# A change to a kernel

A Trainium2 kernel in raw Bass. Each change is traced through the code before it is run; then its result is given, and at the end why.

## The inputs

From the reference program:

~~~python
D_MODEL = 2048
BATCH = 1
SEQ = 256
DEPTH = 1
ATTN_WIDTH = D_MODEL // 2
ATTN_HEAD_DIM = 128
N_ATTN_HEADS = ATTN_WIDTH // ATTN_HEAD_DIM
SSM_WIDTH = D_MODEL - ATTN_WIDTH
SSM_HEAD_DIM = 64
N_SSM_HEADS = SSM_WIDTH // SSM_HEAD_DIM
N_SSM_GROUPS = 2
SSM_HEADS_PER_GROUP = N_SSM_HEADS // N_SSM_GROUPS
D_STATE = 128
SSM_CONV = 4
SSM_CHUNK = 256
SSM_CONV_CH = SSM_WIDTH + 2 * N_SSM_GROUPS * D_STATE
MOBA_BLOCK = 256
MOBA_TOPK = 3
MOBA_Q_CHUNK = 32
REL_BUCKETS = 32
REL_MAX_DIST = 128
FFN_DIM = 5632
FFN_CONV = 3
IN_COLS = 3 * ATTN_WIDTH + 2 * SSM_WIDTH + 2 * N_SSM_GROUPS * D_STATE + N_SSM_HEADS
EPS = 1e-6
GRID_W = 64
MEM_LEN = 256
NA_HEADS = 8
NA_HEAD_DIM = 128
NA_WIDTH = NA_HEADS * NA_HEAD_DIM
NA_ROWS_MAX = 8
NA_COLS = 16
MLA_HEADS = 8
MLA_Q_RANK = 512
MLA_KV_RANK = 256
MLA_NOPE_DIM = 128
MLA_ROPE_DIM = 64
MLA_V_DIM = 128
MLA_QK_DIM = MLA_NOPE_DIM + MLA_ROPE_DIM
MLA_WIDTH = MLA_HEADS * MLA_V_DIM
ROPE_THETA = 10000.0
Q_BLOCK = 128
X_HEADS = 4
def setup_inputs(seed=0):
    out = dict(first_inputs(seed))
    for name, value in second_inputs(seed + 1).items():
        if name != "x":
            out[name + "_2"] = value
    return out
def setup_inputs(seed=0):
    import zlib
    import numpy as np
    out = dict(_drawn_inputs(seed))
    spreads = {}
    factors = {'norm_mix_g': 2.761,
     'conv_ssm_b': 8.0,
     'd_skip': 4.111,
     'ssm_norm_g': 3.47,
     'norm_ffn_g': 3.278,
     'conv_ffn_b': 8.0,
     'ln_mix_2': 2.926,
     'q_norm_2': 8.0,
     'kv_norm_2': 4.916,
     'na_out_norm_2': 5.122,
     'mla_out_norm_2': 5.479,
     'ln_mem_2': 8.0,
     'mem_norm_2': 8.0,
     'ln_ffn_2': 5.037,
     'final_norm_2': 2.789}
    for name, (base, spread) in spreads.items():
        noise = np.random.default_rng([zlib.crc32(name.encode()), seed]).standard_normal(out[name].shape)
        drawn = base * np.exp(spread * noise) if base else spread * noise
        out[name] = __import__('jax').numpy.asarray(drawn.astype(out[name].dtype))
    for name, factor in factors.items():
        out[name] = (out[name] * factor).astype(out[name].dtype)
    return out
~~~

## The kernel

This version passes the check below. Parts that the changes do not touch are left out, as marked.

~~~python
from contextlib import ExitStack
import numpy as np
import concourse.bass as bass
from concourse import mybir
F32 = mybir.dt.float32
F32R = mybir.dt.float32r
I32 = mybir.dt.int32
ALU = mybir.AluOpType
ACT = mybir.ActivationFunctionType
AX_X = mybir.AxisListType.X
P = 128
D = 2048
S = 256
# ... lines 14 to 20 left out
SLOTS = 4
# ... lines 22 to 36 left out
H0 = {k: 2 * v for k, v in T0.items()}
# ... lines 38 to 40 left out
G0, _g = {}, 0
for _name, _n in GROUPS:
    G0[_name] = _g
# ... lines 44 to 97 left out
def block_program(nc, stream, ada, xT, memT, vecs, consts, onehot, relb, rpb_dram, out, rel_dram,
                  k_dram, v_dram):
    ctx = ExitStack()
    with ctx:
        def sb(name, shape, dt=F32):
            return ctx.enter_context(nc.sbuf_tensor(name, shape, dt))
        def sem(name):
            return ctx.enter_context(nc.semaphore(name))
        raw = sb("raw", [P, RAW, TILE])
# ... lines 107 to 114 stand in the diff
        vec = sb("vec", [P, NVEC])
        con = sb("con", [P, NCONST])
        ones = sb("ones", [P, P])
        mod = sb("mod", [P, 6, 16])
        small = sb("small", [P, 64])
        stage_v = sb("stage_v", [P, 1024])
        dts = sb("dts", [P, 12, 32])
# ... lines 122 to 135 left out
        sq = work[:, 0:2048].rearrange("p (r n) -> p r n", r=2)
        tmp = work[:, 2048:4096].rearrange("p (r n) -> p r n", r=2)
        bias = work[:, 0:1024].rearrange("p (r n) -> p r n", r=2)
        logit = work[:, 1024:2048].rearrange("p (r n) -> p r n", r=2)
        prob = work[:, 2048:3072].rearrange("p (r n) -> p r n", r=2)
        probT = work[:, 3072:4096].rearrange("p (r n) -> p r n", r=2)
        conv = work[:, 0:2048].rearrange("p (r c t) -> p r c t", r=2, t=S)
        mix_m = work[:, 768:1536].rearrange("p (r n) -> p r n", r=2)
        seg_in = work[:, 1536:2304].rearrange("p (r n) -> p r n", r=2)
        gram = work[:, 2304:3072].rearrange("p (g n) -> p g n", g=2)
        ps = ctx.enter_context(nc.psum_tensor("ps", [P, 8, 512], F32))
        tab_row = stage_v[0:8, 0:REL]
        def xtok(t, lo, n):
            half, at = lo // 512, lo % 512
            return stage_v[:, lo:lo + n] if t == 0 else v_r[:, half, 512 + at:512 + at + n]
        scratch = arena[:, 14336:15360]
        row_a, row_b, row_c = rstd[:, 0:S], rstd[:, S:2 * S], rstd[:, 2 * S:3 * S]
# ... lines 153 to 159 left out
        def over_chunks(row, n):
            return row.unsqueeze(1).broadcast_to([P, n, S])
# ... lines 162 to 183 left out
        half_used = sem("half_used")
        evac = [sem("evac0"), sem("evac1")]
# ... lines 186 to 209 left out
        rot_ready, rot_done = sem("rot_ready"), sem("rot_done")
        out_ready, s_out = sem("out_ready"), sem("s_out")
        sq2_ready, sq2_done = sem("sq2_ready"), sem("sq2_done")
        r_ready, r_summed, row_ready = sem("r_ready"), sem("r_summed"), sem("row_ready")
        tok_ps, tok_ready = sem("tok_ps"), sem("tok_ready")
# ... lines 215 to 220 stand in the diff
        def const(name, a=0, b=None):
            width = dict(CONST)[name]
# ... lines 223 to 228 stand in the diff
            return ps[:, 4 + 2 * c:6 + 2 * c, :].rearrange("p b (c t) -> p (b c) t", t=S)
        def ada_slot(i):
            if i < 2:
                return ada_ring[:, i]
            return arena[:, 8192 + 1024 * (i - 2):8192 + 1024 * (i - 1)]
        def head_out(u, chunks):
            if chunks == 1:
                return ps[:, 6 + u % 2:7 + u % 2, 0:S]
            return acc(u)[:, 0:chunks, :]
# ... lines 238 to 243 left out
        def _(sp):
            def stream_tile(t, first=False, i=None, step=4):
                if not first:
                    sp.wait_ge(lo_ready, 2 * t - 2 * RAW + 2 if i is None else i * 2 * step + (2 * t - 2 * RAW + 2))
                sp.dma_start(raw[:, t % RAW], stream[t if i is None else i * step + t])\
# ... lines 249 to 300 left out
            stream_tiles(165, T0["down"] + 6)
            stream_tiles(T0["down"] + 6, T0["win2"])
# ... lines 303 to 307 left out
            stream_tiles(T0["gu"] + 6, TILES)
# ... lines 309 to 313 left out
        def _(pool):
            pool.memset(ones[:, :], 1.0).then_inc(ones_ready, 1)
            def low_part(h, i=None):
                pool.wait_ge(hi_ready, h + 1 if i is None else i * 8 + (h + 1))
# ... lines 318 to 325 left out
        def _(act):
            def hi(h, base):
# ... lines 328 to 330 left out
                act.wait_ge(raw_landed[tile_slot], count if h is None else h * 2 + count)
                if h is not None or base >= SLOTS:
                    act.wait_ge(half_used, n - SLOTS + 1)
                act.copy(w_hi[:, base % 4],
                         raw[:, tile_slot, (base % 2) * HALF:(base % 2 + 1) * HALF]).then_inc(hi_ready, 1)
            def his(base, n, h=None):
                for i in range(n):
                    hi(h, base + i)
            def group_done(halves):
                act.wait_ge(half_used, halves)
# ... lines 341 to 350 left out
            def operand(name, q, at, free):
                k = tmp_before(name) + q
                act.wait_ge(tmp_ready, k + 1)
                act.wait_ge(half_used, free)
                act.copy(a_hi[:, at:at + 4, :], tmp_of(k)).then_inc(ah_ready, 1)
# ... lines 356 to 383 left out
            def copies(u):
                act.wait_ge(pt_ready, u + 1)
                act.copy(probT[:, u % 2, :], ps[:, 6 + u % 2, :]).then_inc(pt_copied, 1)
            def head_operand(u, queries, at, gain, free):
# ... lines 388 to 390 left out
                act.wait_ge(half_used, free)
                act.activation(a_hi[:, at, :], o, ACT.Copy, scale=gain).then_inc(ah_ready, 1)
# ... lines 393 to 414 left out
            def slice_out(n):
                if n:
                    act.wait_ge(ada_summed, n)
                for p in range(2):
                    act.wait_ge(ada_used, 32 * n + 31 + p)
                    act.copy(ada_acc[:, p * 1024:(p + 1) * 1024], ada_part(p)).then_inc(acc_out, 1)
# ... lines 421 to 484 left out
            def conv_silu(G, dst, par):
                act.wait_ge(evac[G % 2], G // 2 + 1)
                act.activation(dst, conv[:, par], ACT.Silu).then_inc(silu_ready, 1)
# ... lines 488 to 499 left out
            for j in range(2):
# ... lines 501 to 504 left out
                act.activation(z_r[:, 4 * j:4 * j + 4, :], acc(G), ACT.Silu).then_inc(evac[G % 2], 1)
# ... lines 506 to 511 left out
            def qkv_out(g):
                G = G0["qkv"] + g
                group_done(hq + 8 * g + 8)
                if g < 4:
                    act.copy(region(0, 16)[:, 4 * g:4 * g + 4, :], acc(G)).then_inc(evac[G % 2], 1)
                else:
                    j = g - 4
                    act.copy(v_r[:, :, 512 * j:512 * j + 512], acc_tok(G)).then_inc(evac[G % 2], 1)
            def mixs_high(q):
                act.wait_ge(y_scaled, q + 1)
                act.wait_ge(half_used, hq + 46 + 2 * q)
                act.copy(a_hi[:, 8 + 4 * q:12 + 4 * q, :], z_r[:, 4 * q:4 * q + 4, :]).then_inc(ah_ready, 1)
# ... lines 524 to 541 left out
            for tt in range(2):
                for hf in range(2):
                    act.wait_ge(xt_ready, 2 * tt + hf + 1)
                    act.copy(xtok(tt, hf * 512, 512), ps[:, 4 + 2 * tt + hf, :]).then_inc(xt_copied, 1)
# ... lines 546 to 576 left out
            def residual_ready(name):
                def wait(q):
                    if name in ("down", "down2") and q >= 2:
                        act.wait_ge(evac_b, 2 * (name == "down2") + q - 1)
# ... lines 581 to 584 left out
            ha, hu = H0["wa"], H0["up"]
# ... lines 586 to 597 left out
            for p in range(8):
                act.wait_ge(fs_ready, p + 1)
                act.wait_ge(half_used, hu)
                for j in range(2):
                    c = 2 * p + j
                    ins = act.activation(a_hi[:, c, :], ffn_pair(p)[:, j, :], ACT.Identity, bias=mod[:, 4, c:c + 1])
                ins.then_inc(fh_ready, 1)
            his(hu + 4, 4)
# ... lines 606 to 622 stand in the diff
            def down(name, between):
                base = H0[name]
                def hidden_there(n):
                    if name == "down":
                        act.wait_ge(hid_ready, 2 * n)
                    else:
                        for G in (G0["gu"] + 2 * n - 2, G0["gu"] + 2 * n - 1):
                            act.wait_ge(evac[G % 2], G // 2 + 1)
                for n in range(2):
                    hidden_there(n + 1)
                    act.wait_ge(half_used, base - 6 + 2 * n)
                    hidden_high(n)
                his(base + 4, 4)
                for n in range(2, 22):
                    if n <= 10:
                        hidden_there(n + 1)
                    act.wait_ge(half_used, base + 4 * (n - 1))
                    hidden_high(n)
                    his(base + 4 * n, 4)
                    between(n)
# ... lines 643 to 647 left out
            def fin_operand(q, free):
                residual_ready("down")(q)
# ... lines 650 to 690 left out
            def side(i):
# ... lines 692 to 694 left out
                if i == 2:
                    act.wait_ge(tmp_ready, t_qkv + 1)
                    act.wait_ge(half_used, hw2 + 58)
                    act.copy(a_hi[:, 8:12, :], ckv_r[:, 0:4, :]).then_inc(ah_ready, 1)
                if i == 3:
                    act.wait_ge(tmp_ready, t_qkv + 2)
                    act.wait_ge(half_used, hw2 + 59)
                    act.copy(a_hi[:, 12:14, :], ckv_r[:, 4:6, :]).then_inc(ah_ready, 1)
# ... lines 703 to 761 left out
            def copies_x(u):
                act.wait_ge(pt_ready, u + 1)
                act.copy(probT[:, u % 2, :], ps[:, 5, :]).then_inc(pt_copied, 1)
            def xo_high(q, src):
                act.wait_ge(half_used, hx + 26 + 2 * q)
                act.copy(a_hi[:, 4 * q:4 * q + 4, :], src).then_inc(ah_ready, 1)
            for x in range(4):
                h0 = hx + 8 * x + 8
# ... lines 770 to 776 left out
                his(h0 + 6, 2)
# ... lines 778 to 780 left out
                his(h0 + 8, 1)
                act.wait_ge(o_ready, u + 1)
                if x < 2:
                    act.copy(qx_r[:, 4 * x:4 * x + 4, :], x_out()).then_inc(o_evac, 1)
                else:
                    xo_high(x, x_out())
                his(h0 + 9, 2)
            ho, hg = H0["xo"], H0["gu"]
# ... lines 789 to 800 left out
            his(hg, 2)
            operand("lnffn", 2, 8, ho + 30)
            his(hg + 2, 2)
            ffn_gain(3)
            operand("lnffn", 3, 12, ho + 32)
            his(hg + 4, 2)
            square2(K0["lnffn"] + 2, res_quad(2))
            his(hg + 6, 1)
            square2(K0["lnffn"] + 3, res_quad(3))
            his(hg + 7, 5)
            def gate_silu(par, g, i=None):
# ... lines 812 to 826 stand in the diff
            def fin2_between(n):
                if n in (14, 17):
                    fin2_square((n - 14) // 3)
            down("down2", fin2_between)
            fin2_square(2)
            fin2_square(3)
        @block.tensor
        def _(pe):
            def wait_half(h, i=None, step=0):
                pe.wait_ge(lo_ready, h + 1 if i is None else i * step + (h + 1))
            def half_T(h, out4, c0, first, last, chunks=4, inc=True):
                for k in range(2):
                    for f in range(chunks):
                        w = slice(k * 512 + f * P, k * 512 + (f + 1) * P)
                        o = out4[:, f, :]
                        pe.matmul(o, w_hi[:, h % SLOTS, w], a_hi[:, c0 + k, :], start=first and k == 0 and f % 2 == 0,
                                  stop=False, skip_group_check=True)
                        pe.matmul(o, w_hi[:, h % SLOTS, w], a_lo[:, c0 + k, :], start=False, stop=False,
                                  skip_group_check=True)
# ... lines 846 to 851 stand in the diff
                        w = slice(k * 512, k * 512 + width)
                        a = slice(t * P, (t + 1) * P)
                        pe.matmul(out2[:, t, 0:width], a_hi[:, c0 + k, a], w_hi[:, h % SLOTS, w],
                                  start=first and k == 0, stop=False, skip_group_check=True)
                        pe.matmul(out2[:, t, 0:width], a_lo[:, c0 + k, a], w_hi[:, h % SLOTS, w],
                                  start=False, stop=False, skip_group_check=True)
                        mm = pe.matmul(out2[:, t, 0:width], a_hi[:, c0 + k, a], w_lo[:, h % SLOTS, w],
                                       start=False, stop=last and k == 1, skip_group_check=True)
                mm.then_inc(half_used, 1)
            def al_quad(k):
                pe.wait_ge(al_ready, k)
            def group(kind, G, h0, al=None, i=None, chunks=4):
                n = G // 2
                pe.wait_ge(evac[G % 2], n if i is None else i + n) if (i is not None or n) else None
                for s in range(8):
                    wait_half(h0 + s, i, 16)
                    if al is not None and s % 2 == 0:
                        al_quad(al + s // 2 + 1)
                    if kind == "T":
                        half_T(h0 + s, acc(G), 2 * s, s == 0, s == 7, chunks)
                    else:
                        half_N(h0 + s, acc_tok(G), 2 * s, s == 0, s == 7)
            def groups(kind, name, a, b, al=None):
                G, h = G0[name], H0[name]
                if al is not None:
                    group(kind, G + a, h + 8 * a, al)
                    a += 1
                if (b - a) // 2 >= 2:
                    n = (b - a) // 2
                    with pe.Fori(0, n) as i:
                        group(kind, G + a, h + 8 * a, i=i)
                        group(kind, G + a + 1, h + 8 * a + 8, i=i)
                    a += 2 * n
                for g in range(a, b):
                    group(kind, G + g, h + 8 * g)
            def half_of(kind, name, n, per=8, c0=0, al=None):
                g, s = n // per, n % per
                G, h = G0[name] + g, H0[name] + n
                if s == 0:
                    pe.wait_ge(evac[G % 2], G // 2)
                wait_half(h)
                if al is not None and s % 2 == 0:
                    al_quad(al + s // 2 + 1)
                if kind == "T":
                    half_T(h, acc(G), c0 + 2 * s, s == 0, s == per - 1)
                else:
                    half_N(h, acc_tok(G), c0 + 2 * s, s == 0, s == per - 1)
            def ada_sum(s, bank=7):
                if s < 3:
                    pe.wait_ge(acc_out, 2 * s + 2)
                else:
                    pe.wait_ge(ada_used, 32 * (s + 1))
                if s:
                    pe.wait_ge(mod_ready, s)
                for c in range(16):
                    mm = pe.matmul(ps[:, bank, c:c + 1], ada_acc[:, c * P:(c + 1) * P], ones[:, 0:1],
                                   start=True, stop=True, skip_group_check=True)
                mm.then_inc(ada_summed, 1)
            def row_sums(name, *sums_):
                pe.wait_ge(r_ready, NORM[name])
                for o, parts in sums_:
                    for k, r in enumerate(parts):
                        mm = pe.matmul(o, ones[:, :], r, start=k == 0, stop=k == len(parts) - 1,
                                       skip_group_check=True)
                mm.then_inc(r_summed, 1)
            def transposed(src, o):
                for t in range(2):
                    mm = pe.transpose(o[:, t * P:(t + 1) * P], src[:, t * P:(t + 1) * P], ident)
                mm.then_inc(tok_ps, 1)
# ... lines 921 to 944 left out
            groups("T", "xs", 0, 2, al=al_before("mix"))
# ... lines 946 to 949 left out
            for t in range(2):
                for k in range(16):
# ... lines 952 to 954 left out
                    pe.matmul(o, a_hi[:, k, a], w_hi[:, h % 4, w], start=k == 0, stop=False,
                              skip_group_check=True)
                    pe.matmul(o, a_lo[:, k, a], w_hi[:, h % 4, w], start=False, stop=False,
                              skip_group_check=True)
                    mm = pe.matmul(o, a_hi[:, k, a], w_lo[:, h % SLOTS, w], start=False, stop=k == 15,
                                   skip_group_check=True)
            mm.then_inc(half_used, 2)
            groups("T", "bz", 0, 3)
# ... lines 963 to 975 left out
            for t in range(2):
                for hf in range(2):
                    for c in range(4):
                        mm = pe.transpose(ps[:, 4 + 2 * t + hf, c * P:(c + 1) * P],
                                          xs_r[:, 4 * hf + c, t * P:(t + 1) * P], ident)
                    mm.then_inc(xt_ready, 1)
# ... lines 982 to 984 left out
            for g in range(2):
                pe.matmul(ps[:, 4 + g, 0:S], bc_r[:, g, 0:P], bc_r[:, 2 + g, :], start=True, stop=True,
                          skip_group_check=True)
                pe.matmul(ps[:, 4 + g, S:S + P], bc_r[:, g, P:S], bc_r[:, 2 + g, P:S], start=True,
                          stop=True, skip_group_check=True).then_inc(gram_ready, 1)
            tri, after = const("tri"), const("after")
            def segment(h):
# ... lines 992 to 999 left out
                pe.matmul(o[:, P:S], ones[:, :], r[:, S:S + P], start=False, stop=True,
                          skip_group_check=True)
                pe.matmul(o[:, S:S + P], after, r[:, S:S + P], start=True, stop=True,
                          skip_group_check=True).then_inc(seg_summed, 1)
            def state_out(h):
# ... lines 1005 to 1014 left out
                pe.matmul(o[:, P:S], xtok(1, h * 64, 64), m[:, S:S + P], start=False, stop=True,
                          skip_group_check=True).then_inc(y_ready, 1)
# ... lines 1017 to 1029 left out
            def scores(u):
# ... lines 1031 to 1037 left out
                for qt in range(2):
                    o = ps[:, 4 + u % 2, qt * S:(qt + 1) * S]
                    a = slice(qt * P, (qt + 1) * P)
                    if u < 16:
                        mm = pe.matmul(o, q_r[:, h, a], k_r[:, h, :], start=True, stop=True, skip_group_check=True)
                    else:
                        lo = 64 * (h % 2)
                        pe.matmul(o, qn_r[:, h, a], kn_r[:, h, :], start=True, stop=False, skip_group_check=True)
                        mm = pe.matmul(o, ckv_r[lo:lo + 64, h // 2, a], ckv_r[lo:lo + 64, 6, :], start=False,
                                       stop=True, skip_group_check=True)
                mm.then_inc(s_ready, 1)
# ... lines 1049 to 1051 left out
            def turn(u):
# ... lines 1053 to 1056 left out
                for kt in range(2):
                    for qt in range(2):
                        mm = pe.transpose(ps[:, 6 + u % 2, kt * S + qt * P:kt * S + (qt + 1) * P],
                                          prob[:, u % 2, qt * S + kt * P:qt * S + (kt + 1) * P], ident)
                mm.then_inc(pt_ready, 1)
            def values(u):
# ... lines 1063 to 1068 left out
                for kt in range(2):
                    mm = pe.matmul(o, v[:, kt, h * P:(h + 1) * P], probT[:, u % 2, kt * S:(kt + 1) * S],
                                   start=kt == 0, stop=kt == 1, skip_group_check=True)
                mm.then_inc(o_ready, 1)
# ... lines 1073 to 1091 left out
            for n in range(16):
                if n == 12:
                    pe.wait_ge(al_ready, moba_at(7) + 1)
                    ada_sum(4)
                if n < 4:
                    al_quad(moba_at(2 * n + 1) + 1)
                half_of("T", "wa", n, 4, 0)
            pe.wait_ge(row_ready, 2)
            pe.wait_ge(r_ready, NORM["ffn"])
            for k in range(3):
                pe.matmul(ps[:, 4, 0:S], ones[:, :], early(k), start=k == 0, stop=False, skip_group_check=True)
            for p in range(2):
                if p:
                    pe.wait_ge(sq2_ready, K0["ffn"] + 4)
                else:
                    pe.wait_ge(last_sq, 1)
                for j in range(2 * p, 2 * p + 2):
                    mm = pe.matmul(ps[:, 4, 0:S], ones[:, :], sq2(K0["ffn"] + 3)[:, j, :], start=False, stop=j == 3,
                                   skip_group_check=True)
# ... lines 1111 to 1120 stand in the diff
                def step(half, n, i, first, last):
                    par = n % 2
                    base_n = base + 4 * n
                    pe.wait_ge(hl_ready, hs0 + n + 1 if i is None else i * 2 + (hs0 + n + 1))
                    for s in range(4):
                        cg, kp = s // 2, s % 2
                        if first and kp == 0 and half == 0:
                            pe.wait_ge(evac[sets[cg]], (G + cg) // 2)
                        if first and s == 0 and half == 1:
                            pe.wait_ge(mod_ready, len(ADA_ORDER))
                        wait_half(base_n + s, i, 8)
                        half_T(base_n + s, outs[half][cg], par * 4 + 2 * kp, first and kp == 0,
                               last and kp == 1)
# ... lines 1134 to 1143 stand in the diff
                G, h = win2_group(g), H0["win2"] + n
                if s == 0:
                    pe.wait_ge(evac[G % 2], G // 2)
                wait_half(h)
                if g == 0 and s % 2 == 0:
                    al_quad(al_before("lnmix") + s // 2 + 1)
                c0 = (2 * s + 8) % 16
                if g < 6:
                    half_T(h, acc(G), c0, s == 0, s == 7, 3 if g == 1 else 4)
                else:
                    half_N(h, acc_tok(G), c0, s == 0, s == 7)
            def rotate(name, G, chunks):
                pe.wait_ge(evac[G % 2], G // 2)
                for j, c in enumerate(chunks):
                    mm = pe.matmul(acc(G)[:, j, :], const("rot"), ckv_r[:, c, :], start=True, stop=True,
                                   skip_group_check=True)
                mm.then_inc(rot_ready, 1)
# ... lines 1161 to 1167 left out
            transposed(row_a, ps[:, 7, 0:S])
# ... lines 1169 to 1251 left out
            def scores_x(u):
# ... lines 1253 to 1256 left out
                for qt in range(2):
                    for c in range(4):
                        mm = pe.matmul(ps[:, 4, qt * S:(qt + 1) * S], qx_r[:, 4 * x + c, qt * P:(qt + 1) * P],
                                       kx_r[:, 4 * x + c, :], start=c == 0, stop=c == 3, skip_group_check=True)
                mm.then_inc(s_ready, 1)
            def turn_x(u):
                pe.wait_ge(p_ready, u + 1)
                pe.wait_ge(pt_copied, u)
                for kt in range(2):
                    for qt in range(2):
                        mm = pe.transpose(ps[:, 5, kt * S + qt * P:kt * S + (qt + 1) * P],
                                          prob[:, u % 2, qt * S + kt * P:qt * S + (kt + 1) * P], ident)
                mm.then_inc(pt_ready, 1)
            def values_x(u):
# ... lines 1271 to 1276 left out
                for c in range(4):
                    for kt in range(2):
                        w = slice((4 * x + c) * P, (4 * x + c + 1) * P)
                        mm = pe.matmul(x_out()[:, c, :], vx_r[:, kt, w], probT[:, u % 2, kt * S:(kt + 1) * S],
                                       start=kt == 0, stop=kt == 1, skip_group_check=True)
                mm.then_inc(o_ready, 1)
# ... lines 1283 to 1287 left out
            for x in range(4):
                half, n0 = (xq_half, 8 * x + 8) if x < 3 else (xo_half, 0)
                half(n0)
                half(n0 + 1)
                scores_x(24 + x)
                for n in range(2, 5):
                    half(n0 + n)
                turn_x(24 + x)
                half(n0 + 5)
                if x < 3:
                    half(n0 + 6)
                values_x(24 + x)
                for n in range(7 if x < 3 else 6, 8):
                    half(n0 + n)
            for n in range(8, 32):
                xo_half(n)
            Gg = G0["gu"]
            for n in range(7):
# ... lines 1306 to 1312 stand in the diff
        def _(dve):
            linked = [0]
            def link(ins):
                linked[0] += 1
                ins.then_inc(dve_step, 1)
            def settle(extra=None):
                dve.wait_ge(dve_step, linked[0] if extra is None else extra + linked[0])
            def chunked(ap):
                return ap.rearrange("p (c t) -> p c t", t=S)
            def ada_row(n):
# ... lines 1323 to 1334 left out
                else:
                    dve.wait_ge(ada_used, n - 1)
                    ins = dve.scalar_tensor_tensor(out=a, in0=ada_slot(n % ring), scalar=ck, in1=a,
                                                   op0=ALU.mult, op1=ALU.add)
# ... lines 1339 to 1344 left out
            def ada_mod(s, bank=7):
                dve.wait_ge(ada_summed, s + 1)
                sl = ADA_ORDER[s]
                dve.tensor_tensor(mod[:, s, :], ps[:, bank, 0:16], col("b_ada", 16 * sl, 16), ALU.add)\
                   .then_inc(mod_ready, 1)
                dve.wait_ge(mod_ready, s + 1)
                if sl in (1, 4):
                    g = col("mix_g" if sl == 1 else "ffn_g", 0, 16)
                    dve.scalar_tensor_tensor(out=mod[:, s, :], in0=mod[:, s, :], scalar=1.0, in1=g,
                                             op0=ALU.add, op1=ALU.mult).then_inc(mod_scaled, 1)
                    dve.wait_ge(mod_scaled, 1 if sl == 1 else 2)
# ... lines 1356 to 1375 left out
            def add_up(k, dst, n=4):
                dve.wait_ge(sq2_ready, k + 1)
                dve.tensor_reduce(dst, sq2(k, n).rearrange("p c t -> p t c"), AX_X, ALU.add).then_inc(sq2_done, 1)
# ... lines 1379 to 1394 left out
            def out_rows(dst, G, row, halves, n=4):
                dve.wait_ge(half_used, halves)
                dve.tensor_tensor(dst, acc(G)[:, 0:n, :], over_chunks(row, n), ALU.mult).then_inc(evac[G % 2], 1)
# ... lines 1398 to 1440 left out
            def heads_sum(n, src, dst):
                dve.wait_ge(hsq_ready, n)
                dve.tensor_reduce(dst, src.rearrange("p c t -> p t c"), AX_X, ALU.add).then_inc(r_ready, 1)
            def residual(q, src, halves, signal, gate=None):
                dve.wait_ge(half_used, halves)
# ... lines 1446 to 1454 left out
            def down(name, hs0, residual_of, between):
                for n in range(22):
                    dve.wait_ge(hs_ready, hs0 + n + 1)
                    quad, a = n % 11, (n % 2) * 4
                    dve.tensor_tensor(a_lo[:, a:a + 4, :], hidden[:, 4 * quad:4 * quad + 4, :],
                                      a_hi[:, a:a + 4, :].bitcast(F32), ALU.subtract).then_inc(hl_ready, 1)
                    if n == 12:
                        for c in range(2):
                            G = G0[name] + c
                            residual_of(c, acc(G), H0[name] + 44, evac[G % 2], G // 2 + 1)
                    between(n)
                for c in range(2):
                    residual_of(2 + c, acc_b(c), H0[name] + 86 + 2 * c, evac_b, 2 * (name == "down2") + c + 1)
            def convolve(dst, src, w, b, taps, signal, extra=None):
                for c in range(4):
                    link(dve.tensor_scalar(dst[:, c, :], src[:, c, :], w(c, taps - 1), b(c), ALU.mult,
                                           ALU.add))
                for shift in range(1, taps):
                    settle(extra)
                    for c in range(4):
                        ins = dve.scalar_tensor_tensor(out=dst[:, c, shift:S], in0=src[:, c, 0:S - shift],
                                                       scalar=w(c, taps - 1 - shift),
                                                       in1=dst[:, c, shift:S], op0=ALU.mult, op1=ALU.add)
                        if shift < taps - 1:
                            link(ins)
                ins.then_inc(signal, 1)
            def conv_ssm(name, g, j, par):
                G = G0[name] + g
                dve.wait_ge(half_used, H0[name] + 8 * g + 8)
# ... lines 1484 to 1554 left out
            dve.wait_ge(half_used, H0["dt"] + 2)
# ... lines 1556 to 1675 left out
            def wa_out(q, a, b):
                G = G0["wa"] + q
                dve.wait_ge(half_used, ha + 4 * q + 4)
# ... lines 1679 to 1693 left out
            ada_mod(4)
# ... lines 1695 to 1703 left out
            root(v, ps[:, 4, S:2 * S], row_a)
            def ffn_scaled(p):
                for j in range(2):
                    c = 2 * p + j
                    ins = dve.scalar_tensor_tensor(out=ffn_pair(p)[:, j, :], in0=res[:, c, :], scalar=mod[:, 3, c:c + 1],
                                                   in1=row_a, op0=ALU.mult, op1=ALU.mult)
                ins.then_inc(fs_ready, 1)
            def ffn_low(p):
                dve.wait_ge(fh_ready, p + 1)
                for j in range(2):
                    c = 2 * p + j
                    ins = dve.scalar_tensor_tensor(out=a_lo[:, c, :], in0=ffn_pair(p)[:, j, :], scalar=mod[:, 4, c:c + 1],
                                                   in1=a_hi[:, c, :].bitcast(F32), op0=ALU.add, op1=ALU.subtract)
                ins.then_inc(fl_ready, 1)
            ffn_scaled(0)
            ffn_scaled(1)
            for p in range(8):
                ffn_low(p)
                if p < 6:
# ... lines 1723 to 1739 stand in the diff
                dve.wait_ge(silu_ready, base if i is None else i * 2 + base)
                o = hidden[:, 2 * g:2 * g + 2, :] if i is None else hidden[:, bass.ds(i * 4 + 2 * g, 2), :]
                dve.tensor_tensor(o, conv[:, g % 2, 0:2, :], conv[:, g % 2, 2:4, :], ALU.mult)\
                   .then_inc(hid_ready, 1)
            def last_slice_rows(i):
                for s in range(4):
# ... lines 1746 to 1749 left out
                    dve.scalar_tensor_tensor(out=a, in0=ada_slot(s % 2),
                                             scalar=small[:, bass.ds(i * 2 + (16 + s // 2), 1)], in1=a,
                                             op0=ALU.mult, op1=ALU.add).then_inc(ada_used, 1)
            dve.wait_ge(ada_summed, 5)
            link(dve.memset(ada_acc, 0.0))
            hu = H0["up"]
# ... lines 1756 to 1759 left out
            def up_turn(g0, i=None):
                for g in range(g0, g0 + 2):
                    up_conv(g, i, None if i is None else i * PER_TURN)
                    up_gate(g - 1, i)
            before = linked[0]
            with dve.Fori(0, 8) as i:
                last_slice_rows(i)
                up_turn(2, i)
            assert linked[0] - before == PER_TURN
            linked[0] = before + 8 * PER_TURN
            up_turn(18)
            up_turn(20)
            up_gate(21)
            ada_mod(5)
            def residual_row(q, src, halves, signal, count, row):
                dve.wait_ge(half_used, halves)
                t = scratch.rearrange("p (c t) -> p c t", t=S)
                link(dve.tensor_tensor(t, src, over_chunks(row, 4), ALU.mult))
                settle()
                dve.tensor_tensor(res_quad(q), res_quad(q), t, ALU.add).then_inc(signal, 1)
                dve.wait_ge(signal, count)
            def fin_low(q):
                low_of_ring("lnmix", q, (4 * q + 8) % 16)
            def fin_sums(q):
                add_up(K0["lnmix"] + 2 * q, part(q))
                add_up(K0["lnmix"] + 2 * q + 1, part2(q))
            def fin_between(n):
                if n in (15, 18):
                    fin_low((n - 15) // 3)
                    fin_sums((n - 15) // 3)
            down("down", 0, lambda q, src, halves, signal, _: residual(q, src, halves, signal, 5), fin_between)
            fin_low(2)
            fin_low(3)
            fin_sums(2)
            fin_sums(3)
# ... lines 1795 to 1802 left out
            link(dve.tensor_scalar(v2, v2, EPS, None, ALU.add))
            settle()
            root(v2, u2, row_b)
            dve.tensor_tensor(row_a, row_b, row_c, ALU.mult).then_inc(row_ready, 1)
            dve.wait_ge(row_ready, 3)
            hw2 = H0["win2"]
            out_rows(ckv_r[:, 0:4, :], win2_group(0), row_a, hw2 + 8)
            dve.wait_ge(fg_ready, 4)
            for q in range(4):
                ins = dve.tensor_tensor(res_quad(q), res_quad(q), over_chunks(row_c, 4), ALU.mult)
            link(ins)
            out_rows(ckv_r[:, 4:7, :], win2_group(1), row_a, hw2 + 16, 3)
# ... lines 1815 to 1818 left out
            out_rows(q_r[:, 0:4, :], win2_group(2), row_a, hw2 + 24)
            def rotated(n, G, chunks, a, b):
# ... lines 1821 to 1823 left out
                link(dve.tensor_tensor(sc, acc(G)[:, 0:chunks, :], over_chunks(const("sin"), chunks), ALU.mult))
                link(dve.tensor_tensor(x, x, over_chunks(const("cos"), chunks), ALU.mult))
                settle()
                dve.tensor_tensor(x, x, sc, ALU.add).then_inc(rot_done, 1)
# ... lines 1828 to 1837 left out
            def out_tok(dst, G, i, halves):
                dve.wait_ge(half_used, halves)
# ... lines 1840 to 1932 left out
            for q in range(2):
                G = G0["xo"] + q
                residual(q, acc(G), ho + 8 * q + 8, evac[G % 2])
                add_up(K0["lnffn"] + q, part(q))
            G = G0["xo"] + 2
            residual(2, acc(G), ho + 24, evac[G % 2])
# ... lines 1939 to 1941 left out
            residual(3, acc(G), ho + 32, evac[G % 2])
            low_of_ring("lnffn", 3, 12)
            add_up(K0["lnffn"] + 2, part(2))
            add_up(K0["lnffn"] + 3, part(3))
            parts_ready(29)
# ... lines 1947 to 1972 stand in the diff
                    add_up(K0["fin2"] + q, part(q))
            down("down2", 22, lambda q, src, halves, signal, count: residual_row(q, src, halves, signal, count, row_a),
                 fin2_between)
            add_up(K0["fin2"] + 2, part(2))
            add_up(K0["fin2"] + 3, part(3))
# ... lines 1978 to 1997 left out
def _cols(v, width=P):
    return np.asarray(v).reshape(-1, width).T
# ... lines 2000 to 2002 left out
    after = (p[:, None] > p[None, :]).astype(np.float32)
# ... lines 2004 to 2025 left out
def _layout(a):
# ... lines 2027 to 2037 left out
    up = a["w_up"][0]
# ... lines 2039 to 2085 left out
~~~

## The check

Each version is built for the chip and then run in the instruction-level simulator with its race detector on. The run must end, and the outputs must be finite and agree with the reference within bounds. A version can fail by a data race, a semaphore race, a deadlock, NaN or inf, wrong values, a read of memory that it has not written, or a refusal by the build. The simulator fills memory that was never written with NaN and refuses most reads of bytes that still belong to an earlier tile.

## Change 1, to the kernel above

~~~diff
--- before.py
+++ after.py
@@ -107,8 +107,8 @@
         w_hi = sb("w_hi", [P, SLOTS, HALF], F32R)
         w_lo = sb("w_lo", [P, SLOTS, HALF], F32R)
         res = sb("res", [P, 16, S])
-        a_hi = sb("a_hi", [P, 16, S], F32R)
-        a_lo = sb("a_lo", [P, 16, S], F32R)
+        a_both = sb("a_both", [P, 2, 16, S], F32R)
+        a_hi, a_lo = a_both[:, 0], a_both[:, 1]
         arena = sb("arena", [P, 15 * 1024])
         work = sb("work", [P, 4096])
         rstd = sb("rstd", [P, 3 * S])
@@ -215,6 +215,7 @@
         last_res, last_sq = sem("last_res"), sem("last_sq")
         fs_ready, fh_ready, fl_ready = sem("fs_ready"), sem("fh_ready"), sem("fl_ready")
         xr_ready, mod_scaled = sem("xr_ready"), sem("mod_scaled")
+        lc_ready, two_added = sem("lc_ready"), sem("two_added")
         fg_ready, hsq_ready, gs_ready = sem("fg_ready"), sem("hsq_ready"), sem("gs_ready")
         def col(name, i=0, n=1):
             return vec[:, V0[name] + i:V0[name] + i + n]
@@ -223,6 +224,10 @@
             return con[:, C0[name] + a:C0[name] + (width if b is None else b)]
         def acc(G):
             return ps[:, 2 * (G % 2):2 * (G % 2) + 2, :].rearrange("p b (c t) -> p (b c) t", t=S)
+        def acc_two(g):
+            return ps[:, 4 * (g % 2):4 * (g % 2) + 4, :].rearrange("p c (a t) -> p c a t", t=S)
+        def low_sums(g):
+            return work[:, 2048 + g % 2 * 1024:3072 + g % 2 * 1024].rearrange("p (c t) -> p c t", t=S)
         def acc_tok(G):
             return ps[:, 2 * (G % 2):2 * (G % 2) + 2, :]
         def acc_b(c):
@@ -606,17 +611,28 @@
             def ffn_silu(par, G, i=None):
                 act.wait_ge(evac[G % 2], G // 2 + 1 if i is None else i + (G // 2 + 1))
                 act.activation(conv[:, par, 0:2, :], conv[:, par, 0:2, :], ACT.Silu).then_inc(silu_ready, 1)
+            def second_sums(name, g, i=None):
+                halves = H0[name] + 8 * g + 8
+                act.wait_ge(half_used, halves if i is None else i * 16 + halves)
+                taken = g - 1 if name == "up" else 22 + g - 3
+                if taken > 0:
+                    act.wait_ge(two_added, taken if i is None else i * 2 + taken)
+                act.copy(low_sums(g), acc_two(g)[:, :, 1, :]).then_inc(lc_ready, 1)
             his(H0["up"] + 8, 4)
+            second_sums("up", 0)
+            his(H0["up"] + 12, 2)
             ffn_silu(0, G0["up"])
-            his(H0["up"] + 12, 4)
+            his(H0["up"] + 14, 2)
             with act.Fori(0, 10) as i:
                 for p in range(2):
                     his(H0["up"] + 16 + 8 * p, 4, h=i * 16)
+                    second_sums("up", 1 + p, i)
+                    his(H0["up"] + 20 + 8 * p, 2, h=i * 16)
                     ffn_silu((1 + p) % 2, G0["up"] + 1 + p, i)
-                    his(H0["up"] + 20 + 8 * p, 4, h=i * 16)
-            his(H0["down"], 2)
+                    his(H0["up"] + 22 + 8 * p, 2, h=i * 16)
+            his(H0["down"], 4)
+            second_sums("up", 21)
             ffn_silu(1, G0["up"] + 21)
-            his(H0["down"] + 2, 2)
             def hidden_high(n):
                 quad, a = n % 11, (n % 2) * 4
                 act.copy(a_hi[:, a:a + 4, :], hidden[:, 4 * quad:4 * quad + 4, :]).then_inc(hs_ready, 1)
@@ -812,15 +828,23 @@
                 act.wait_ge(gs_ready, g + 1 if i is None else i * 2 + (g + 1))
                 act.activation(conv[:, par, 0:2, :], conv[:, par, 0:2, :], ACT.Silu).then_inc(silu_ready, 1)
             gate_silu(0, 0)
-            his(hg + 12, 4)
-            with act.Fori(0, 10) as i:
-                for p in range(2):
-                    his(hg + 16 + 8 * p, 4, h=i * 16)
-                    gate_silu((1 + p) % 2, 1 + p, i)
-                    his(hg + 20 + 8 * p, 4, h=i * 16)
-            his(H0["down2"], 2)
-            gate_silu(1, 21)
-            his(H0["down2"] + 2, 2)
+            his(hg + 12, 7)
+            gate_silu(1, 1)
+            his(hg + 19, 5)
+            for g in range(2, 4):
+                his(hg + 8 * g + 8, 4)
+                second_sums("gu", g)
+                his(hg + 8 * g + 12, 2)
+                gate_silu(g % 2, g)
+                his(hg + 8 * g + 14, 2)
+            with act.Fori(0, 9) as i:
+                for g in range(4, 6):
+                    n = 4 if g == 4 else 4
+                    his(hg + 8 * g + 8, n, h=i * 16)
+                    second_sums("gu", g, i)
+                    his(hg + 8 * g + 12, 2, h=i * 16)
+                    gate_silu(g % 2, g, i)
+                    his(hg + 8 * g + 14, 2, h=i * 16)
             def fin2_square(q):
                 residual_ready("down2")(q)
                 square2(K0["fin2"] + q, res_quad(q))
@@ -846,6 +870,23 @@
                         mm = pe.matmul(o, w_lo[:, h % SLOTS, w], a_hi[:, c0 + k, :], start=False,
                                        stop=last and k == 1, skip_group_check=True)
                 mm.then_inc(half_used, 1)
+            def half_two(h, g, c0, first, last):
+                for k in range(2):
+                    for f in range(4):
+                        w = slice(k * 512 + f * P, k * 512 + (f + 1) * P)
+                        o = acc_two(g)[:, f]
+                        pe.matmul(o, w_hi[:, h % SLOTS, w], a_both[:, :, c0 + k, :], start=first and k == 0,
+                                  stop=False, skip_group_check=True)
+                        mm = pe.matmul(o[:, 0, :], w_lo[:, h % SLOTS, w], a_hi[:, c0 + k, :], start=False,
+                                       stop=last and k == 1, skip_group_check=True)
+                mm.then_inc(half_used, 1)
+            def group_two(name, g, i=None):
+                G, h0 = G0[name] + g, H0[name] + 8 * g
+                n = G // 2
+                pe.wait_ge(evac[G % 2], n if i is None else i + n)
+                for s in range(8):
+                    wait_half(h0 + s, i, 16)
+                    half_two(h0 + s, g, 2 * s, s == 0, s == 7)
             def half_N(h, out2, c0, first, last, width=512):
                 for k in range(2):
                     for t in range(2):
@@ -1111,10 +1152,13 @@
             mm.then_inc(r_summed, 1)
             for n in range(8):
                 pe.wait_ge(fl_ready, n + 1)
-                half_of("T", "up", n)
-            groups("T", "up", 1, 22)
-            ada_sum(5)
-            def down(name, hs0):
+                wait_half(H0["up"] + n)
+                half_two(H0["up"] + n, 0, 2 * n, n == 0, n == 7)
+            group_two("up", 1)
+            with pe.Fori(0, 10) as i:
+                for g in range(2, 4):
+                    group_two("up", g, i)
+            def down(name, hs0, within=None):
                 G, base = G0[name], H0[name]
                 outs = [[acc(G), acc(G + 1)], [acc_b(0), acc_b(1)]]
                 sets = [G % 2, (G + 1) % 2]
@@ -1134,10 +1178,12 @@
                 for half in range(2):
                     n0 = 11 * half
                     step(half, n0, None, True, False)
+                    if within is not None and half == 0:
+                        within()
                     with pe.Fori(0, 5) as i:
                         step(half, n0 + 1, i, False, False)
                         step(half, n0 + 2, i, False, False)
-            down("down", 0)
+            down("down", 0, lambda: ada_sum(5))
             four, four2 = [part(k) for k in range(4)], [part2(k) for k in range(4)]
             def win2_half(n):
                 g, s = n // 8, n % 8
@@ -1306,7 +1352,13 @@
                 half_of("T", "gu", n, al=al_before("lnffn"))
             row_sums("lnffn", (ps[:, 4, 0:S], four))
             half_of("T", "gu", 7)
-            groups("T", "gu", 1, 22)
+            group("T", Gg + 1, H0["gu"] + 8)
+            pe.wait_ge(evac[(Gg + 1) % 2], (Gg + 1) // 2 + 1)
+            for g in range(2, 4):
+                group_two("gu", g)
+            with pe.Fori(0, 9) as i:
+                for g in range(4, 6):
+                    group_two("gu", g, i)
             down("down2", 22)
             row_sums("fin2", (ps[:, 0, 0:S], four))
         @block.vector
@@ -1723,17 +1775,21 @@
                     if p >= 2:
                         dve.wait_ge(fl_ready, p - 1)
                     ffn_scaled(p + 2)
+            def both_sums(g, n, i=None):
+                dve.wait_ge(lc_ready, n + 1 if i is None else i * 2 + (n + 1))
+                o = acc_two(g)[:, :, 0, :]
+                dve.tensor_tensor(o, o, low_sums(g), ALU.add).then_inc(two_added, 1)
+                dve.wait_ge(two_added, n + 1 if i is None else i * 2 + (n + 1))
             def up_conv(g, i=None, extra=None):
                 G = G0["up"] + g
-                base = H0["up"] + 8 * g + 8
-                dve.wait_ge(half_used, base if i is None else i * 16 + base)
+                both_sums(g, g, i)
                 if g >= 2:
                     dve.wait_ge(hid_ready, g - 1 if i is None else i * 2 + (g - 1))
                 def column(name, n, k):
                     if i is None:
                         return col(name, n)
                     return vec[:, bass.ds(i * k + (V0[name] + n), 1)]
-                convolve(conv[:, g % 2], acc(G), lambda c, t: column("cf_w", 12 * g + 3 * c + t, 24),
+                convolve(conv[:, g % 2], acc_two(g)[:, :, 0, :], lambda c, t: column("cf_w", 12 * g + 3 * c + t, 24),
                          lambda c: column("cf_b", 4 * g + c, 8), 3, evac[G % 2], extra)
             def up_gate(g, i=None):
                 base = 3 + g + 1
@@ -1947,26 +2003,29 @@
             means("lnffn", (v1, D))
             root(v1, u1, row_a)
             hg = H0["gu"]
+            def gu_sums(g):
+                return acc(G0["gu"] + g) if g < 2 else acc_two(g)[:, :, 0, :]
             def gate_rows(g, i=None):
-                G = G0["gu"] + g
-                halves = hg + 8 * g + 8
-                dve.wait_ge(half_used, halves if i is None else i * 16 + halves)
-                dve.tensor_tensor(conv[:, g % 2, 0:2, :], acc(G)[:, 0:2, :], over_chunks(row_a, 2), ALU.mult)\
+                if g < 2:
+                    dve.wait_ge(half_used, hg + 8 * g + 8)
+                else:
+                    both_sums(g, 22 + g - 2, i)
+                dve.tensor_tensor(conv[:, g % 2, 0:2, :], gu_sums(g)[:, 0:2, :], over_chunks(row_a, 2), ALU.mult)\
                    .then_inc(gs_ready, 1)
             def swiglu(g, i=None):
                 G, base = G0["gu"] + g, 25 + g + 1
                 dve.wait_ge(silu_ready, base if i is None else i * 2 + base)
                 o = hidden[:, 2 * g:2 * g + 2, :] if i is None else hidden[:, bass.ds(i * 4 + 2 * g, 2), :]
-                dve.tensor_tensor(o, acc(G)[:, 2:4, :], conv[:, g % 2, 0:2, :], ALU.mult)\
+                dve.tensor_tensor(o, gu_sums(g)[:, 2:4, :], conv[:, g % 2, 0:2, :], ALU.mult)\
                    .then_inc(evac[G % 2], 1)
             def gu_out(g, i=None):
                 gate_rows(g, i)
                 swiglu(g, i)
-            gu_out(0)
-            with dve.Fori(0, 10) as i:
-                for g in range(1, 3):
+            for g in range(4):
+                gu_out(g)
+            with dve.Fori(0, 9) as i:
+                for g in range(4, 6):
                     gu_out(g, i)
-            gu_out(21)
             def fin2_between(n):
                 if n in (15, 18):
                     q = (n - 15) // 3
~~~

### Trace

1. The hunks, in order.
- `a_hi` and `a_lo` become the two planes of one tensor `a_both` [P, 2, 16, S], with the same total bytes.
- Semaphores `lc_ready` and `two_added` are added.
- `acc_two(g)` views PSUM banks 0-3 (even g) or 4-7 (odd g), one bank per chunk with two 256-column halves. `low_sums(g)` views `work[:, 2048:3072]` or `work[:, 3072:4096]`.
- ACT gets `second_sums`, which copies the second halves to `low_sums`, and its `his` calls are regrouped in "up".
- ACT "gu" is rescheduled: groups 0 and 1 the old way, 2 and 3 unrolled, nine trips for the rest.
- PE gets `half_two` and `group_two`.
- PE "up" uses them. `ada_sum(5)` leaves the end of "up", and `down` takes a `within` argument.
- `within` is called in `down` after the first `step` of half 0, and "down" passes `ada_sum(5)`.
- PE "gu" adds an evac wait after group 1, then uses `group_two`.
- DVE gets `both_sums`, and `up_conv` reads `acc_two`.
- DVE `gate_rows` and `swiglu` use `gu_sums`, with unrolled groups 0-3.

2. Operand shape of `half_two`. The moving operand `a_both[:, :, c0 + k, :]` is [128, 2, 256], which is 512 columns. The output `acc_two(g)[:, f]` is 512 fp32, exactly one 2 KiB bank. The Trainium skill's PSUM page bounds one matmul output by one bank, so this fits. Does `start` wipe a neighbour? Each f has its own bank, and only its k = 0 matmul of the first half carries `start`, so the bits cleared belong to that chunk alone. The w_lo product then adds on columns 0-255. The sum is hi·hi + lo·hi in the first half and hi·lo in the second, the same three products as `half_T`.

3. `both_sums`: `dve.tensor_tensor(o, o, low_sums(g), ALU.add)` has one PSUM input and one SBUF input, and writes fp32 to PSUM in place. That keeps to the skill's limit of one PSUM tensor input. It is followed by a wait on its own `two_added`, so the convolution reads the finished sum.

4. Do `low_sums` slots get overwritten early? For up, `taken = g - 1`: g = 2 waits for two_added 1, the add of g = 0, which used the same slot. A middle trip of the loop, i = 5, p = 1 (g = 12), waits 5*2 + 1 = 11, the add of g = 10. g = 21 waits 20, the add of g = 19. For gu g = 2, taken = 21, the add of up 20, same slot. gu 21 is g = 5 with i = 8: 24 + 16 = 40, and the add of gu 19 has n = 39, so count 40. These agree. On DVE, `22 + g - 2` waits lc_ready 23 for gu 2, the 23rd copy. All counts match.

5. ACT copy against DVE in the same bank. DVE touches group g's banks only after `lc_ready` g + 1, and ACT copies only after half_used has covered group g. PE rewrites those banks for g + 2 after `evac[G % 2]`, which the last convolution instruction raises. The banks are therefore handed over in turn.

6. The first up group lost the `evac` wait of `half_of`, and banks 0-3 now span both old parities. The remaining gate is `fl_ready`, raised by DVE in `ffn_low`. That follows on the same queue after `wa_out` and after row_a, which is computed from the residual. The body of `wa_out` is partly left out, so its internal waits are not seen. In gu, the new wait `evac[(Gg + 1) % 2] >= (Gg + 1) // 2 + 1` releases gu 1 before gu 2 writes banks 0-3, and `group_two` itself waits for gu 0.

7. Does the ACT regrouping block PE? The highest `his` before `second_sums("up", 0)` is H0 + 11, which waits for half_used H0 + 8, the count that copy needs too. Before `second_sums("up", 21)` the highest is H0["down"] + 3, needing half_used H0["down"], again the same count. In gu, `his(hg + 12, 7)` ends at hg + 18, needing half_used hg + 15, which PE reaches inside gu 1. Nothing circular here.

8. The moved `ada_sum(5)`. First its bank: it writes bank 7 after `step(half 0, n 0)`. That step waits evac for both parities, thus for up 20 and 21, provided "down" follows "up" in G0. The table is left out, but the old bank rotation used the same counters. Bank 7 is free then, and `acc_b` is not written until half 1.

9. Who consumes it? DVE's `ada_mod(5)` begins `dve.wait_ge(ada_summed, s + 1)`, that is 6. Each `ada_sum` increments `ada_summed` once, so 6 needs the sixth call, `ada_sum(5)`. Is DVE's call still where it was? The printed DVE code reads `up_turn(20)`, `up_gate(21)`, `ada_mod(5)`, then definitions, then `down("down", 0, ...)`. No hunk touches this stretch, and no line in it is left out.

10. What must happen before PE calls `ada_sum(5)`? PE issues `step(half, n0, None, True, False)` with half = 0, n0 = 0. Its first wait is `pe.wait_ge(hl_ready, hs0 + n + 1 ...)` with hs0 = 0, n = 0, i None, so hl_ready >= 1. `within()` comes after that step in PE's program.

11. Who raises hl_ready? The printed increment is in DVE's `down`: `dve.tensor_tensor(a_lo[...], hidden[...], a_hi[...].bitcast(F32), ALU.subtract).then_inc(hl_ready, 1)`. "down" is called with hs0 = 0 and "down2" with 22, so "down" owns counts 1-22 and no earlier increment is budgeted. That instruction sits behind `ada_mod(5)` on DVE's in-order queue.

12. The cycle: DVE stands at ada_summed >= 6 and needs PE's `ada_sum(5)`. PE stands at hl_ready >= 1 and needs DVE's first trip of `down`. Could ACT break it? ACT raises hs_ready through `hidden_high`, but only DVE turns that into hl_ready. ACT then stops in `his(base + 4, 4)` because half_used does not advance. Before the change, `ada_sum(5)` stood ahead of `down` on PE, so the wait was met. Nothing in the diff moves `ada_mod(5)`.

13. Weighing. The arithmetic, slots and bank turns of the new scheme hold in the printed lines. The unseen evac waits around `wa_out` and the unseen users of `work[:, 2048:4096]` leave a small chance of a race reported earlier. The circular wait between PE and DVE at the start of "down" occurs on every schedule. The forecast is a hang there.

Verdict before the run: it deadlocks (chance of passing: 3 in 100).

### Result

The version deadlocked.

~~~text
DeadlockException: Deadlock detected!
simulate(): machine quiescent with 8 timeline(s) still parked — deadlock:
  Core 0: PE waits for DVE, DVE waits for PE.
  The program has branches, so an instruction said to be still to come may never run.
  Core 0: PE is stuck at I-9134 (EventSemaphore, just before kernel.py:866): hl_ready (Sem137) is 0 and must be >= 1. DVE I-17494 (TensorTensor, kernel.py:1511) would add 1, but comes 2 instructions after I-17491, where DVE is stuck; 43 more instructions would add to it.
  Core 0: DVE is stuck at I-17491 (TensorTensor, kernel.py:1400): ada_summed (Sem126) is 5 and must be >= 6. PE I-9252 (Matmult, kernel.py:948) would add 1, but comes 114 instructions after I-9134, where PE is stuck.
  Core 0: SP is stuck at I-18388 (FusedRegOps, just before kernel.py:253): lo_ready (Sem119) is 366 and must be >= 368. PL I-979 (TensorTensor, kernel.py:323) adds 1 on each pass of its loop, and PL is stuck in that loop at I-1003; 11 more instructions would add to it.
  Core 0: PL is stuck at I-1003 (TensorTensor, kernel.py:323): hi_ready (Sem118) is 366 and must be >= 367. ACT I-2172 (TensorCopy, kernel.py:339) would add 1, but ACT is stuck at it; 393 more instructions would add to it.
  Core 0: ACT is stuck at I-2172 (TensorCopy, kernel.py:339): half_used (Sem120) is 362 and must be >= 363. PE I-9158 (Matmult, kernel.py:870) would add 1, but comes 24 instructions after I-9134, where PE is stuck; 265 more instructions would add to it.
~~~

## Trying a fix

Step 12 found it: PE at `hl_ready` 0 of 1, DVE at `ada_summed` 5 of 6. `ada_mod(5)` moves behind DVE's first `hl_ready`. A second cycle, hidden: ACT's ninth "gu" trip reaches `hg + 180`, `down2` half 4, needing half 0 consumed, before `gate_silu` of group 21; that tail is peeled.

~~~diff
--- before.py
+++ after.py
@@ -838,5 +838,5 @@
                 gate_silu(g % 2, g)
                 his(hg + 8 * g + 14, 2)
-            with act.Fori(0, 9) as i:
+            with act.Fori(0, 8) as i:
                 for g in range(4, 6):
                     n = 4 if g == 4 else 4
@@ -846,4 +846,12 @@
                     gate_silu(g % 2, g, i)
                     his(hg + 8 * g + 14, 2, h=i * 16)
+            for g in range(20, 22):
+                his(hg + 8 * g + 8, 4)
+                second_sums("gu", g)
+                if g < 21:
+                    his(hg + 8 * g + 12, 2)
+                gate_silu(g % 2, g)
+                if g < 21:
+                    his(hg + 8 * g + 14, 2)
             def fin2_square(q):
                 residual_ready("down2")(q)
@@ -1827,5 +1835,4 @@
             up_turn(20)
             up_gate(21)
-            ada_mod(5)
             def residual_row(q, src, halves, signal, count, row):
                 dve.wait_ge(half_used, halves)
@@ -1844,4 +1851,6 @@
                     fin_low((n - 15) // 3)
                     fin_sums((n - 15) // 3)
+                if n == 0:
+                    ada_mod(5)
             down("down", 0, lambda q, src, halves, signal, _: residual(q, src, halves, signal, 5), fin_between)
             fin_low(2)
~~~

DVE now raises `hl_ready` 1, PE finishes the first step and `ada_sum(5)`, and `ada_mod(5)` precedes the residual at n = 12 and the `mod_ready` wait of half 1. Eight ACT trips cover groups 4-19; the unrolled 20 and 21 stop at `down2` half 3, so `his(base + 4, 4)` repeats nothing. Left-out aliases of `ada_acc` or of the upper half of `work` are the remaining risk; a pass is more likely than not. Chance of passing: 80 in 100.

The patched version passed the check.

The pass confirms that the wait between PE and DVE is gone; the patched version was not run on a chip. It cures the fault and keeps `ada_sum(5)` inside `down`. The "gu" hunk was not tested alone, and its half numbers rest on the left-out table `T0`. DVE now waits at n = 0 for the sum. By the printed lines, a later n before the residual at n = 12 would also serve.

## Why change 1 failed

The deciding rule is this: each engine runs its own stream in order, and two waits that each need the other's later instruction can never be met. Before the change `ada_sum(5)` stood ahead of `down("down", 0)` on PE, which protected these lines. The Trainium skill's page on debugging hangs lists an unsatisfiable set of semaphore waits as a cause of hangs, so a chip would hang too.

The trace in hindsight. Steps 9 to 12 decided it, and the message confirms both waits and ACT's stop.

Step 7, "Nothing circular here", is false for "gu" if, as is likely, `down2` follows its 22 groups of 8 halves directly. At g = 5, i = 8, ACT then issues eight halves from H0["down2"], although `down` issues base + 4 to base + 7 itself. No run showed this second cycle; in the patched version `if g < 21` removes it. Step 13's "hold in the printed lines" speaks of arithmetic, slots and bank turns, and leaves this prefetch out.

Step 4, "All counts match", misses that `taken` is 0 for g = 1 of "up", so odd groups 3 to 19 get no `two_added` wait; `evac` and `half_used` order them.

Steps 6 and 8 rested on left-out lines.

To carry over. When an instruction that another engine waits for is moved behind a wait, check whether that wait needs, directly or through other engines, something that the other engine issues only after its own wait. When a loop replaces an unrolled tail, count what its last trip prefetches.
